# A change to a kernel

A Trainium2 kernel in raw Bass. Each change is traced through the code before it is run; then its result is given, and at the end why.

## The inputs

From the reference program:

~~~python
D_MODEL = 2048
BATCH = 1
SEQ = 256
DEPTH = 1
HEAD_DIM = 128
MIX_WIDTH = D_MODEL
A_WIDTH = MIX_WIDTH // 2
B_WIDTH = MIX_WIDTH - A_WIDTH
A_HEADS = A_WIDTH // HEAD_DIM
B_SUB_DIM = HEAD_DIM // 2
B_HEADS = B_WIDTH // (2 * B_SUB_DIM)
B_VDIM = 2 * B_SUB_DIM
IN_WIDTH = 3 * A_WIDTH + 3 * B_WIDTH
D_FF = 5632
ROPE_THETA = 500000.0
ROPE_FRACTION = 4
DILATED_PATTERNS = ((128, 1), (512, 4), (2048, 16))
Q_BLOCK = 128
EPS = 1e-6
kernel_name = "hybrid_dilated_diff_macaron_block"
_drawn_inputs = setup_inputs
def setup_inputs(seed: int = 0) -> dict:
    key = jax.random.key(seed)
    ks = jax.random.split(key, 20)
    f32 = jnp.float32
    def nrm(k, shape, scale):
        return jax.random.normal(k, shape, f32) * scale
    def gain(k, shape):
        return 1.0 + 0.02 * jax.random.normal(k, shape, f32)
    return {
        "x": jax.random.normal(ks[0], (BATCH, SEQ, D_MODEL), f32),
        "ffn1_norm": gain(ks[1], (DEPTH, D_MODEL)),
        "ffn1_w_in": nrm(ks[2], (DEPTH, D_MODEL, 2 * D_FF), D_MODEL ** -0.5),
        "ffn1_w_out": nrm(ks[3], (DEPTH, D_FF, D_MODEL), D_FF ** -0.5),
        "mix_norm": gain(ks[4], (DEPTH, D_MODEL)),
        "w_in": nrm(ks[5], (DEPTH, D_MODEL, IN_WIDTH), D_MODEL ** -0.5),
        "a_q_norm": gain(ks[6], (DEPTH, HEAD_DIM)),
        "a_k_norm": gain(ks[7], (DEPTH, HEAD_DIM)),
        "b_q_norm": gain(ks[8], (DEPTH, B_SUB_DIM)),
        "b_k_norm": gain(ks[9], (DEPTH, B_SUB_DIM)),
        "lambda_q1": nrm(ks[10], (DEPTH, B_SUB_DIM), 0.1),
        "lambda_k1": nrm(ks[11], (DEPTH, B_SUB_DIM), 0.1),
        "lambda_q2": nrm(ks[12], (DEPTH, B_SUB_DIM), 0.1),
        "lambda_k2": nrm(ks[13], (DEPTH, B_SUB_DIM), 0.1),
        "a_out_norm": gain(ks[14], (DEPTH, HEAD_DIM)),
        "b_out_norm": gain(ks[15], (DEPTH, B_VDIM)),
        "w_out": nrm(ks[16], (DEPTH, MIX_WIDTH, D_MODEL), MIX_WIDTH ** -0.5),
        "ffn2_norm": gain(ks[17], (DEPTH, D_MODEL)),
        "ffn2_w_in": nrm(ks[18], (DEPTH, D_MODEL, 2 * D_FF), D_MODEL ** -0.5),
        "ffn2_w_out": nrm(ks[19], (DEPTH, D_FF, D_MODEL), D_FF ** -0.5),
    }
def setup_inputs(seed=0):
    import zlib
    import numpy as np
    out = dict(_drawn_inputs(seed))
    spreads = {}
    factors = {'ffn1_norm': 4.724,
     'a_q_norm': 5.378,
     'a_k_norm': 5.477,
     'b_q_norm': 6.316,
     'b_k_norm': 5.483,
     'lambda_q1': 200.0,
     'a_out_norm': 99.676,
     'b_out_norm': 123.568,
     'ffn2_norm': 26.12,
     'lambda_q2': 59.568,
     'lambda_k2': 26.12}
    for name, (base, spread) in spreads.items():
        noise = np.random.default_rng([zlib.crc32(name.encode()), seed]).standard_normal(out[name].shape)
        drawn = base * np.exp(spread * noise) if base else spread * noise
        out[name] = __import__('jax').numpy.asarray(drawn.astype(out[name].dtype))
    for name, factor in factors.items():
        out[name] = (out[name] * factor).astype(out[name].dtype)
    return out
~~~

## The kernel

This version passes the check below. Parts that the changes do not touch are left out, as marked.

~~~python
from contextlib import ExitStack
import numpy as np
import concourse.bass as bass
from concourse import mybir
ALU = mybir.AluOpType
ACT = mybir.ActivationFunctionType
F32 = mybir.dt.float32
F32R = mybir.dt.float32r
I32 = mybir.dt.int32
AX_X = mybir.AxisListType.X
P = 128
SEQ = 256
TT = SEQ // P
# ... lines 14 to 17 left out
NC = 512
KT = 4
KD = D // P
# ... lines 21 to 29 left out
RAW = 4
RING = 4
UK = 2
PARTS_D = [KT] * (KD // KT)
# ... lines 34 to 38 left out
KS = 5
K_PLAIN = KD - 2 * KS
IN_LOOPS = FFN_ITERS - 1
IN_FIRST = 16
G0, G1, U0, U1, B11, B12, B21, B22, T1 = range(9)
# ... lines 44 to 48 left out
IN_SUMS = 5
# ... lines 50 to 59 left out
IN_ORDER = [unit for i in range(IN_LOOPS) for unit in loop_units(i)]
# ... lines 61 to 63 left out
LAST = {}
for v, (i, name, _, _, _) in enumerate(IN_ORDER):
    FIRST.setdefault((i, name), v)
    LAST[i, name] = v
# ... lines 68 to 79 left out
LONG_RAW = ((0, 0, 0), (0, 2, 0), (2, 0, 0), (TSLOT, 0, 1), (2, 2, 0), (1, 2, 0), (TSLOT, 0, 3), (1, 0, 2), (3, 0, 0),
            (3, 2, 0), (2, 0, 0), (0, 2, 4), (2, 2, 0), (3, 0, 0), (3, 2, 0))
SHORT_RAW = LONG_RAW[:X3] + ((3, 0, 0), (TSLOT, 0, 4), (3, 2, 0))
PERIODS = ((0, 0, (3, 4)), (0, 1, (6, 7)), (0, 2, (9, 10)), (1, 0, (0, 1)), (1, 1, (3,)), (1, 2, (4,)), (1, 3, (6,)))
N_LONG = 4
OUT_ENDS = OUT_FIRST + N_LONG * LONG + (len(PERIODS) - N_LONG) * SHORT
OUT_UNITS = OUT_ENDS + 8
END_SLOTS = (2, 0, 1, 3)
OUT_LANDED = [2 + len(PERIODS)] * 2 + [2 + len(PERIODS) + N_LONG] * 2
SUMS = IN_SUMS * IN_LOOPS + 4 * len(PERIODS)
# ... lines 90 to 93 left out
def out_source(v):
    if v < OUT_FIRST:
        return v // 2, v % 2 * UK, 1, 0
    if v >= OUT_ENDS:
        slot = END_SLOTS[(v - OUT_ENDS) // 2]
# ... lines 99 to 101 left out
    slot, k0, made = (LONG_RAW if m < N_LONG else SHORT_RAW)[w]
# ... lines 103 to 110 left out
UNIT = np.cumsum([0, UNITS_IN, OUT_UNITS, 2 * GROUPS * SEG, 8 * len(PARTS_D), UNITS_IN, OUT_UNITS]).tolist()
READS = np.cumsum([[0, 0, 0], [1, 0, 0], [2, 2, 0], [6, 6, 0], [1, 2, 1], [1, 0, 0], [2, 2, 0]], axis=0).tolist()
IN1, OUT1, QKV, PROJ, IN2, OUT2 = range(6)
# ... lines 114 to 136 left out
def hybrid_layer_kernel(nc, x, ffn1_norm, ffn1_w_in, ffn1_w_out, mix_norm, w_in, a_q_norm, a_k_norm, b_q_norm,
# ... lines 138 to 143 left out
    with ExitStack() as ctx:
# ... lines 145 to 161 left out
        h_hi = sb("h_hi", [P, KD, SEQ], F32R)
        h_lo = sb("h_lo", [P, KD, SEQ], F32R)
        w_hi = sb("w_hi", [P, RING, UK, NC], F32R)
        w_lo = sb("w_lo", [P, RING, UK, NC], F32R)
# ... lines 166 to 173 left out
        with ExitStack() as loaded:
            w_raw = sb("w_raw", [P, RAW, KT, NC], F32, loaded)
        with ExitStack() as sums:
            sb("w_plain", [P, RAW - 1, KT, NC], F32, sums)
            t_1 = sb("t_1", [P, KS, NC], F32, sums)
            b_11 = sb("b_11", [P, KS, NC], F32, sums)
            b_12 = sb("b_12", [P, KS, NC], F32, sums)
            b_21 = sb("b_21", [P, KS, NC], F32, sums)
            b_22 = sb("b_22", [P, KS, NC], F32, sums)
            s_hi = sb("s_hi", [P, 4, KT, P], F32R, sums)
            act_raw = sb("act_raw", [P, IN_LOOPS * KT, SEQ], F32, sums)
        sb("w_room", [P, RAW, KT, NC])
# ... lines 186 to 188 left out
        wide = act_raw[:, 0:2 * KS, :]
        s_raw = act_raw[:, 2 * KS:4 * KS, :].rearrange("p a s -> p (a s)").rearrange("p (f k s) -> p f k s", k=KS, s=P)
# ... lines 191 to 221 left out
        acc = [ctx.enter_context(nc.psum_tensor(f"acc{i}", [P, TT, NC], F32)) for i in range(2)]
        turn = [ctx.enter_context(nc.psum_tensor(f"turn{i}", [P, TT * NC], F32)) for i in range(2)]
# ... lines 224 to 230 left out
        banks = acc + [turn[1][:, :].rearrange("p (t n) -> p t n", n=NC)]
# ... lines 232 to 258 left out
        raw_landed = [sem(f"raw_landed{i}") for i in range(RAW)]
        hi_ready = sem("hi_ready")
        lo_ready = sem("lo_ready")
# ... lines 262 to 277 left out
        sum_ready = sem("sum_ready")
# ... lines 279 to 309 left out
        first_half = sem("first_half")
# ... lines 311 to 321 left out
        def in_raw(piece):
            if piece < B11:
                k0 = UK if piece == U1 else 0
                return w_raw[:, PIECE_SLOT[piece], k0:k0 + PIECE_K[piece][1], :]
            return {B11: b_11, B12: b_12, B21: b_21, B22: b_22, T1: t_1}[piece][:, :, :]
# ... lines 327 to 332 left out
        def tail():
            return [(SEG * (GROUPS - 1) + i, sum(TAIL[:i]), count) for i, count in enumerate(TAIL)]
# ... lines 335 to 337 left out
        def _(sp):
            def load(src, col, k0, count, slot, freed=None):
                if freed is not None:
                    sp.wait_ge(lo_ready, freed)
                sp.dma_start(w_raw[:, slot % RAW, 0:count, :],
                             src[:, k0:k0 + count, bass.ds(col, NC)]).then_inc(raw_landed[slot % RAW], 16)
            def load_chunk(src, col, parts, stage, p0, first=0, last=None):
                for j in range(first, len(parts) if last is None else last):
                    load(src, col, sum(parts[:j]), parts[j], j, 2 * (p0 + j - RAW + 1) + UNIT[stage])
            def load_first(src, s_in, first=0, last=2 * len(PARTS_D)):
                for n in range(first, last):
                    load(src, n // len(PARTS_D) * FF, n % len(PARTS_D) * KT, KT, n, UNIT[s_in] + 2 * (n - RAW + 1))
            def load_in(src, s_in, i, piece, freed=None):
                if freed is not None:
                    sp.wait_ge(lo_ready, UNIT[s_in] + IN_FIRST + freed + 1)
                elif piece < B11:
                    sp.wait_ge(lo_ready, UNIT[s_in] + 2 * (PIECE_SLOT[piece] + len(PARTS_D) + 1))
                elif s_in == IN2:
                    sp.wait_ge(units_used, UNIT[s_in])
                col = (i + 1) * NC + (piece in (U0, U1, B12, B22)) * FF
                if piece < B11:
                    k0, count = PIECE_K[piece]
                    landed = up_landed if piece == U1 else raw_landed[PIECE_SLOT[piece]]
                else:
                    k0, count = K_PLAIN + (KS if piece in (B21, B22) else 0), KS
                    landed = block_landed[piece - B11]
                sp.dma_start(in_raw(piece), src[:, k0:k0 + count, col:col + NC]).then_inc(landed, 16)
# ... lines 365 to 370 stand in the diff
                    load_in(src, s_in, i, U0, LAST[i - 1, "UC"])
                if later:
                    for piece, user in ((B12, "P7"), (B22, "P3"), (G0, "GB"), (G1, "GC"), (B21, "P4")):
                        load_in(src, s_in, i + 1, piece, LAST[i, user])
# ... lines 375 to 382 stand in the diff
                down = tiled(w2)
                for slot, user in ((0, "GB"), (1, "UA"), (2, "UC"), (3, "P4")):
                    load(down, slot // 2 * NC, slot % 2 * KT, KT, slot,
                         UNIT[s_in] + IN_FIRST + LAST[IN_LOOPS - 1, user] + 1)
                for m, (p, g, js) in enumerate(PERIODS[:N_LONG]):
                    at, prev = UNIT[s_out] + period_at(m), UNIT[s_out] + period_at(m) - LONG
                    a, b, j = 2 * p * NC, (2 * p + 1) * NC, S_BLOCKS[g] * KT
                    load(down, a, j, KT, 0, prev + Q4 + 1 if m else UNIT[s_out] + 2)
# ... lines 391 to 395 left out
                if gain is not None:
                    sp.wait_ge(act_ready, ROUNDS)
                    sp.wait_ge(s_raw_ready, S_GROUPS)
                    sp.dma_start(gain_row[:, :], gain.to_broadcast([P, D])).then_inc(gain_landed, 16)
# ... lines 400 to 406 left out
                for m in range(N_LONG, len(PERIODS)):
# ... lines 408 to 412 left out
                    sp.wait_ge(sum_ready, SUMS * n + IN_SUMS * IN_LOOPS + 4 * (m + 1))
# ... lines 414 to 416 left out
            gate_up1 = tiled(ffn1_w_in)
            half = NC // 2
            sp.dma_start(x_sb[:, :, 0:half], x_dram[:, :, 0:half]).then_inc(x_half_landed, 16)
            sp.dma_start(w_raw[:, 0, 0:UK, :], gate_up1[:, 0:UK, 0:NC]).then_inc(w_half_landed[0], 16)
            sp.dma_start(x_sb[:, :, half:NC], x_dram[:, :, half:NC]).then_inc(x_landed[0], 16)
            sp.dma_start(w_raw[:, 0, UK:KT, :], gate_up1[:, UK:KT, 0:NC]).then_inc(raw_landed[0], 16)
            for c in range(1, 4):
                cols = slice(c * NC, (c + 1) * NC)
                sp.dma_start(x_sb[:, :, cols], x_dram[:, :, cols]).then_inc(x_landed[c], 16)
                if c == 1:
                    sp.dma_start(w_raw[:, 1, 0:UK, :], gate_up1[:, KT:KT + UK, 0:NC]).then_inc(w_half_landed[1], 16)
                    sp.dma_start(w_raw[:, 1, UK:KT, :], gate_up1[:, KT + UK:2 * KT, 0:NC]).then_inc(raw_landed[1], 16)
# ... lines 429 to 441 stand in the diff
                sp.dma_start(dst, gain.to_broadcast([P, gain.shape[1]])).then_inc(const_landed, 16)
            for n, gain in enumerate((a_q_norm, a_k_norm)):
                sp.dma_start(gain_col[:, n:n + 1], gain.rearrange("o d -> d o")).then_inc(const_landed, 16)
            for n, gain in enumerate((b_q_norm, b_k_norm)):
                for c in range(2):
                    sp.dma_start(gain_col[SUB * c:SUB * (c + 1), TT + n:TT + n + 1],
                                 gain.rearrange("o d -> d o")).then_inc(const_landed, 16)
            for n, vec in enumerate((lambda_q1, lambda_k1, lambda_q2, lambda_k2)):
                sp.dma_start(lam_in[:, n, :], vec.to_broadcast([P, SUB])).then_inc(const_landed, 16)
            for piece in (G1, U1, U0):
                load_in(gate_up1, IN1, 0, piece)
            ffn(ffn1_w_in, ffn1_w_out, IN1, OUT1, mix_norm)
            qkv_w = tiled(w_in)
            for g in range(GROUPS):
                base = (GROUP_AT[g] // 2) * 3 * (D // 2) + (GROUP_AT[g] % 2) * NC
                for kind in range(3):
                    if g == 0 and kind == 0:
                        for slot, units in ((0, 4), (1, 6), (2, 6), (3, 8)):
                            load(qkv_w, base, KT * slot, KT, slot, UNIT[OUT1] + OUT_ENDS + units)
                    else:
                        load_chunk(qkv_w, base + kind * (D // 2), PARTS_D, QKV, SEG * g + 4 * kind)
                if g == 0:
                    sp.wait_ge(units_used, UNIT[QKV])
                    sp.dma_start(mask[:, :, :], consts[:, P:P + TT * SEQ]
                                 .rearrange("p (t s) -> p t s", t=TT)).then_inc(mask_landed, 16)
            sp.wait_ge(rows_ready, ROWS[R_MIX] - UNREADY)
            sp.dma_start(gain_row[:, :], ffn2_norm.to_broadcast([P, D])).then_inc(gain_landed, 16)
            proj_w = tiled(w_out)
            for n, (c, j) in enumerate(PROJ_ORDER):
                load(proj_w, c * NC, GROUP_AT[j] * KT, KT, n, 2 * (n - RAW + 1) + UNIT[PROJ])
            ffn(ffn2_w_in, ffn2_w_out, IN2, OUT2, None)
            for c in range(3):
                wait_read(sp, OUT2, c)
                sp.dma_start(out_dram[:, :, c * NC:(c + 1) * NC],
                             x_sb[:, :, c * NC:(c + 1) * NC]).then_inc(stored, 16)
            for t in range(TT):
                sp.wait_ge(last_rows, t + 1)
                sp.dma_start(out_dram[:, t, 3 * NC:4 * NC], x_sb[:, t, 3 * NC:4 * NC]).then_inc(stored, 16)
            sp.wait_ge(stored, 80)
# ... lines 481 to 498 stand in the diff
                    if split is not None and v % 2 == 0:
                        pe.wait_ge(turn_split, splits(split + v // 2 + 1))
                    k0, count = unit_k(parts, v)
                    unit(u0 + v, k0, count, lhs, bank, (v == 0,) * TT, (v == 2 * len(parts) - 1,) * TT)
            def bank_wait(stage, b, uses):
                if not isinstance(uses, int) or READS[stage][b] + uses:
                    pe.wait_ge(bank_free[b], uses + READS[stage][b])
            def turn_rows(r, buf, split, pair=None, copied=None):
# ... lines 507 to 512 left out
                for k in range(4):
                    for t in range(TT):
                        mm = nc.tensor.transpose(turn4[pair][:, k, t * P:(t + 1) * P],
                                                 rows[:, buf, t, k * P:(k + 1) * P], ident)
                mm.then_inc(rows_turned, 1)
            def turn_x(c, pair, ks):
                for k in ks:
                    for t in range(TT):
                        at = c * NC + k * P
                        mm = nc.tensor.transpose(turn4[pair][:, k, t * P:(t + 1) * P], x_sb[:, t, at:at + P], ident)
                return mm
            def turn_norm(c, split):
                pe.wait_ge(x_landed[c], 16)
                if split:
                    pe.wait_ge(turn_split, split)
                turn_x(c, xg_at[c], range(4)).then_inc(rows_turned, 1)
# ... lines 529 to 559 stand in the diff
                return lambda k: tuple(a[:, k0 + k, t * P:(t + 1) * P] for a in h)
            def sum_of(n):
                def part(k):
                    if k < KT:
                        return s_hi[:, n - 1, k, :], s_lo[:, n - 1, k, :]
                    return s_hi_more[:, n - 1, :], s_lo_more[:, n - 1, :]
                return part
            def early_pass(v, w, lhs, kks, start=False):
                for kk in kks:
                    k = UK * v + kk
                    for t in range(TT):
                        mm = nc.tensor.matmul(acc[0][:, t, :], lhs[:, k, t * P:(t + 1) * P], w[:, v, kk, :],
                                              start=start and kk == 0, stop=False)
                return mm
            def early_unit(v, split, count):
                pe.wait_ge(hi_ready, v + 1)
                early_pass(v, w_hi, h_hi, range(UK))
                pe.wait_ge(split, count)
                early_pass(v, w_hi, h_lo, range(UK))
                pe.wait_ge(lo_ready, v + 1)
                early_pass(v, w_lo, h_hi, range(UK)).then_inc(units_used, 1)
            def first_unit():
                pe.wait_ge(half_hi, 1)
                pe.wait_ge(first_hi, 1)
                early_pass(0, w_hi, h_hi, range(1), True)
                pe.wait_ge(x_landed[0], 16)
                turn_x(0, xg_at[0], range(2, 4)).then_inc(rows_turned, 1)
                pe.wait_ge(hi_ready, 1)
                early_pass(0, w_hi, h_hi, range(1, UK))
                pe.wait_ge(half_split, 1)
                early_pass(0, w_hi, h_lo, range(UK))
                pe.wait_ge(first_split, 1)
                early_pass(0, w_lo, h_hi, range(1))
                pe.wait_ge(lo_ready, 1)
                early_pass(0, w_lo, h_hi, range(1, UK)).then_inc(units_used, 1)
            def hidden_first(s_in, r0):
                u0 = UNIT[s_in]
                bank_wait(s_in, 0, 0)
                if s_in == IN1:
# ... lines 599 to 615 left out
            def hidden(s_in, i, r0, n):
                done = IN_LOOPS * n + i
                up = i > 0
                if i == 0 and s_in == IN2:
# ... lines 620 to 633 left out
                form(s_in, i, "P2", block_of(1, 0), banks[0][:, 0, :], False, False)
                turn_rows(r0 + i, 0, splits(r0), None, r0 + i)
                form(s_in, i, "P6", sum_of(2), partial[0], False, True)
                pe.wait_ge(turn_hi, r0 + i + 1)
                form(s_in, i, "P7", sum_of(3), product[6], True, True)
                pe.wait_ge(c12_seeded, done + 1)
                form(s_in, i, "P3", sum_of(4), banks[1][:, 0, :], False, False)
                pe.wait_ge(u3_seeded, done + 1)
                for name in ("GA", "GB", "GC"):
                    plain_unit(s_in, i, name, 0)
                form(s_in, i, "P4", block_of(1, 1), banks[0][:, 1, :], False, True)
            def hidden_last(s_in, n):
                pe.wait_ge(c22_seeded, IN_LOOPS * (n + 1))
# ... lines 647 to 659 stand in the diff
                return tuple(a[:, k0:k0 + UK, t * P:(t + 1) * P] for a in act)
            def out_sum(g, f):
                return tuple(a[:, 4 * g + f - 1, :].rearrange("p (k s) -> p k s", s=P) for a in h)
            def period(s_out, n, m):
                p, g, js = PERIODS[m]
                u0 = UNIT[s_out] + period_at(m)
                j = S_BLOCKS[g]
                begin, end = g == 0, m in (N_LONG - 2, len(PERIODS) - 1)
                opens, closes = m == N_LONG - 1, m == N_LONG - 2
                rounds = ROUNDS * n + 1
                def plain(w, jj, half, bank, start=False, stop=(False, False)):
                    unit(u0 + w, KT * jj + UK * half, UK, act, bank, (False, start), stop)
# ... lines 672 to 680 left out
                out_form(u0 + Q2, out_block(j, 1, 0), banks[0][:, 0, :], opens, False)
# ... lines 682 to 692 left out
                out_form(u0 + Q3, out_sum(g, 4), banks[1][:, 0, :], opens, False)
# ... lines 694 to 697 left out
                if m >= N_LONG:
                    plain(X3, js[0], 0, 1)
                    out_form(u0 + SHORT_Q4, out_block(j, 1, 1), banks[0][:, 1, :], False, False)
# ... lines 701 to 707 left out
                out_form(u0 + Q4, out_block(j, 1, 1), banks[0][:, 1, :], False, closes)
# ... lines 709 to 737 left out
            def turn_qk(u):
# ... lines 739 to 742 left out
                for a in range(2):
                    for t in range(TT):
                        mm = nc.tensor.transpose(qk_turn[:, a, t * P:(t + 1) * P],
                                                 qkv[:, g % 2, a, t, n * HD:(n + 1) * HD], ident)
                mm.then_inc(qk_turned, 1)
            def scores(u):
# ... lines 749 to 753 left out
                for c in range(subs):
                    part = slice(c * width, (c + 1) * width)
                    for t in range(TT):
                        mm = nc.tensor.matmul(score[:, c, t, :], qk_t[part, 0, t * P:(t + 1) * P],
                                              qk_t[part, 1, :], start=True, stop=True)
                mm.then_inc(scored, 1)
            def turn_weights(u):
                pe.wait_ge(weights_ready, u + 1)
                src = weights if u < B_HEADS else probs[:, 0]
                for kt in range(TT):
                    for t in range(TT):
                        mm = nc.tensor.transpose(w_turn[:, kt, t * P:(t + 1) * P],
                                                 src[:, t, kt * P:(kt + 1) * P], ident)
                mm.then_inc(w_turned, 1)
            def values(u):
# ... lines 769 to 773 left out
                for t in range(TT):
                    for kt in range(TT):
                        mm = nc.tensor.matmul(head_acc[:, t, :], w_t[:, kt, t * P:(t + 1) * P],
                                              qkv[:, g % 2, 2, kt, n * HD:(n + 1) * HD],
                                              start=kt == 0, stop=kt == TT - 1)
                mm.then_inc(head_done, 1)
            def attention_step(s):
# ... lines 781 to 793 left out
                if turned_at(s):
# ... lines 795 to 797 left out
                    for k in range(4):
                        for t in range(TT):
                            mm = nc.tensor.transpose(turn4[0][:, k, t * P:(t + 1) * P],
                                                     rows[:, g % 2, t, k * P:(k + 1) * P], ident)
                    mm.then_inc(rows_turned, 1)
            def project(n):
                c, j = PROJ_ORDER[n // 2]
                v = 2 * j + n % 2
                bank, before = place(PROJ, c)
                if v == 0 and bank < 2:
                    bank_wait(PROJ, bank, before)
# ... lines 809 to 813 left out
                unit(UNIT[PROJ] + n, k0, count, (mix_hi, mix_lo), bank, (v == 0,) * TT, (v == UNITS_D - 1,) * TT)
# ... lines 815 to 824 left out
            ffn(IN1, OUT1, ROWS[R_FFN1], 0, False)
# ... lines 826 to 845 left out
            ffn(IN2, OUT2, ROWS[R_FFN2], 1, True)
        @block.scalar
        def _(act):
            def split_hi(stage, first, last, parts):
                for v in range(first, last):
                    u = UNIT[stage] + v
                    count = unit_k(parts, v % (2 * len(parts)))[1]
                    slot = v // 2 % RAW
                    act.wait_ge(raw_landed[slot], (LANDED[stage][slot] + v // 2 // RAW + 1) * 16)
                    if u >= RING:
                        act.wait_ge(units_used, u - RING + 1)
                    k0 = v % 2 * UK
                    nc.scalar.activation(w_hi[:, u % RING, 0:count, :], w_raw[:, slot, k0:k0 + count, :],
                                         ACT.Copy).then_inc(hi_ready, 1)
            def split_in_hi(s_in, n, first, last):
                for v in range(first, last):
                    i, name, piece, k0, count = IN_ORDER[v]
                    u = UNIT[s_in] + IN_FIRST + v
                    sums, done = SUMS * n + IN_SUMS * i, IN_LOOPS * n + i + 1
                    if name == "P5":
                        act.wait_ge(sum_ready, sums + 1)
                    elif name == "P7":
                        act.wait_ge(sum_ready, sums + (3 if k0 else 2))
                    elif name == "P6":
                        act.wait_ge(sum_ready, sums + (5 if k0 else 4))
                    elif name == "P4":
                        act.wait_ge(full_sum_landed[1 if k0 else 0], 16 * done)
                    elif piece == U1:
                        act.wait_ge(up_landed, 16 * done)
                    elif piece < B11:
                        act.wait_ge(raw_landed[PIECE_SLOT[piece]], (LANDED[s_in][PIECE_SLOT[piece]] + 2 + i + 1) * 16)
                    else:
                        act.wait_ge(block_landed[piece - B11], 16 * done)
                    act.wait_ge(units_used, u - RING + 1)
                    nc.scalar.activation(w_hi[:, u % RING, 0:count, :], in_raw(piece)[:, k0:k0 + count, :],
                                         ACT.Copy).then_inc(hi_ready, 1)
            def split_out_hi(s_out, n, first, last):
                for v in range(first, last):
                    u = UNIT[s_out] + v
                    slot, k0, landed, made = out_source(v)
                    if made:
                        act.wait_ge(sum_ready, SUMS * n + IN_SUMS * IN_LOOPS + made)
                    else:
                        act.wait_ge(raw_landed[slot], (LANDED[s_out][slot] + landed) * 16)
                    act.wait_ge(units_used, u - RING + 1)
                    src = t_raw if slot == TSLOT else w_raw[:, slot, k0:k0 + UK, :]
                    nc.scalar.activation(w_hi[:, u % RING, :, :], src, ACT.Copy).then_inc(hi_ready, 1)
# ... lines 893 to 895 left out
            def scale_hi(c, ks, done):
                for k in ks:
                    s = nc.scalar.activation(h_hi[:, 4 * c + k, :], turn4[xg_at[c]][:, k, :], ACT.Copy,
# ... lines 899 to 910 left out
            def seed_p1(s_in, n, i):
# ... lines 912 to 915 left out
                act.wait_ge(units_used, UNIT[s_in] + IN_FIRST + LAST[i, "P1"] + 1)
                nc.scalar.activation(acc[0][:, 0, :], partial[0], ACT.Copy).then_inc(p1_seeded, 1)
            def copy_u2(s_in, n, i):
                act.wait_ge(units_used, UNIT[s_in] + IN_FIRST + LAST[i, "P6"] + 1)
# ... lines 920 to 936 left out
            def round_sums(n, g):
                act.wait_ge(s_raw_ready, S_GROUPS * n + 2 + g)
                nc.scalar.activation(h_hi[:, 4 * g:4 * g + 4, :], s_out_rows, ACT.Copy).then_inc(s_hi_ready, 1)
            def copy_m1(s_out, n, p, m):
                if p:
                    act.wait_ge(s_ready, S_GROUPS * (n + 1))
                else:
                    act.wait_ge(sum_ready, SUMS * n + IN_SUMS * IN_LOOPS + 4 * (m + 1))
                act.wait_ge(units_used, UNIT[s_out] + period_at(m) + Q1 + 1)
                nc.scalar.activation(rows[:, p, 0, :], product[1], ACT.Copy).then_inc(m1_copied, 1)
            def silu(s_in, n, i):
                act.wait_ge(units_used, UNIT[s_in] + IN_FIRST + LAST[i, "P4"] + 1)
# ... lines 949 to 1151 left out
            nc.scalar.activation(w_hi[:, 0, 0, :], w_raw[:, 0, 0, :], ACT.Copy).then_inc(first_hi, 1)
            nc.scalar.activation(w_hi[:, 0, 1, :], w_raw[:, 0, 1, :], ACT.Copy).then_inc(hi_ready, 1)
            act.wait_ge(rows_turned, 1)
            scale_hi(0, range(2, 4), turn_hi)
            split_hi(IN1, 1, 2, PARTS_D)
# ... lines 1157 to 1159 left out
            nc.scalar.activation(w_hi[:, 2, :, :], w_raw[:, 1, 0:UK, :], ACT.Copy).then_inc(hi_ready, 1)
            split_hi(IN1, 3, 4, PARTS_D)
# ... lines 1162 to 1165 left out
            split_hi(IN1, 4, 5, PARTS_D)
            scale_norm(2)
            ffn(IN1, OUT1, ROWS[R_FFN1], 0, lambda: act.wait_ge(x_landed[3], 16), False)
            for g in range(GROUPS):
                for j in range(SEG):
# ... lines 1171 to 1180 left out
                    if g == 0 and j == 1:
                        turn_split_hi(ROWS[R_NORMX] + 3, h_hi, 12, xg_at[3])
# ... lines 1183 to 1191 left out
            for v in range(sum(TAIL) + 4, 2 * len(PROJ_ORDER) + 4):
# ... lines 1193 to 1196 left out
                if v - 4 in XG_TURN:
                    c = XG_TURN[v - 4]
                    turn_split_hi(ROWS[R_NORM2] + c, h_hi, 4 * c, 0)
            ffn(IN2, OUT2, ROWS[R_FFN2], 1, lambda: wait_read(act, PROJ, 3), True)
        @block.vector
        def _(dve):
# ... lines 1203 to 1207 left out
            def split_lo(stage, first, last, parts):
                for v in range(first, last):
                    count = unit_k(parts, v % (2 * len(parts)))[1]
                    dve.wait_ge(hi_ready, UNIT[stage] + v + 1)
                    k0 = v % 2 * UK
                    slot = (UNIT[stage] + v) % RING
                    nc.vector.tensor_tensor(w_lo[:, slot, 0:count, :], w_raw[:, v // 2 % RAW, k0:k0 + count, :],
                                            w_hi[:, slot, 0:count, :].bitcast(F32),
                                            ALU.subtract).then_inc(lo_ready, 1)
            def split_in_lo(s_in, first, last):
                for v in range(first, last):
                    _, _, piece, k0, count = IN_ORDER[v]
                    u = UNIT[s_in] + IN_FIRST + v
                    dve.wait_ge(hi_ready, u + 1)
                    nc.vector.tensor_tensor(w_lo[:, u % RING, 0:count, :], in_raw(piece)[:, k0:k0 + count, :],
                                            w_hi[:, u % RING, 0:count, :].bitcast(F32), ALU.subtract).then_inc(lo_ready, 1)
            def split_out_lo(s_out, first, last):
                for v in range(first, last):
                    u = UNIT[s_out] + v
                    slot, k0, _, _ = out_source(v)
                    dve.wait_ge(hi_ready, u + 1)
                    src = t_raw if slot == TSLOT else w_raw[:, slot, k0:k0 + UK, :]
                    nc.vector.tensor_tensor(w_lo[:, u % RING, :, :], src, w_hi[:, u % RING, :, :].bitcast(F32),
                                            ALU.subtract).then_inc(lo_ready, 1)
            def weight_sum(o, a, b, op):
                nc.vector.tensor_tensor(o, a, b, op).then_inc(sum_ready, 1)
# ... lines 1234 to 1238 left out
            def scale_lo(c, ks, done):
                for k in ks:
                    at = 4 * c + k
                    s = nc.vector.scalar_tensor_tensor(h_lo[:, at, :], turn4[xg_at[c]][:, k, :], norm_col[:, at:at + 1],
                                                       h_hi[:, at, :].bitcast(F32), ALU.mult, ALU.subtract)
# ... lines 1244 to 1247 left out
            def inverse_root(y, src, width, done=None, count=0):
# ... lines 1249 to 1253 left out
                for step in range(3):
                    link(nc.vector.tensor_tensor(square, y, y, ALU.mult))
                    link(nc.vector.scalar_tensor_tensor(square, square, -0.5, mean, ALU.mult, ALU.mult))
                    last = nc.vector.scalar_tensor_tensor(y, square, 1.5, y, ALU.add, ALU.mult)
                    if step < 2 or done is None:
                        link(last)
                    else:
                        last.then_inc(done, 1)
# ... lines 1262 to 1285 left out
            def first_sum(s_in, n, i):
                done = IN_LOOPS * n + i
                dve.wait_ge(lo_ready, UNIT[s_in] + IN_FIRST + (LAST[i - 1, "P6"] + 1 if i else 0))
                dve.wait_ge(block_landed[B11 - B11], 16 * (done + 1))
                dve.wait_ge(block_landed[B12 - B11], 16 * (done + 1))
# ... lines 1291 to 1294 left out
            def third_sum(n, i, k0, k1):
                dve.wait_ge(block_landed[B22 - B11], 16 * (IN_LOOPS * n + i + 1))
                dve.wait_ge(sum_ready, SUMS * n + IN_SUMS * i + 1)
                weight_sum(b_12[:, k0:k1, :], b_22[:, k0:k1, :], b_12[:, k0:k1, :], ALU.add)
            def second_sum(s_in, i, k0, k1):
                dve.wait_ge(lo_ready, UNIT[s_in] + IN_FIRST + LAST[i, "P5"] + 1)
# ... lines 1301 to 1306 left out
            def make_u3(s_in, n, i):
                dve.wait_ge(units_used, UNIT[s_in] + IN_FIRST + LAST[i, "P7"] + 1)
# ... lines 1309 to 1313 left out
            def gate(s_in, n, i):
                dve.wait_ge(units_used, UNIT[s_in] + IN_FIRST + LAST[i, "UC"] + 1)
# ... lines 1316 to 1318 left out
            def hidden(s_in, i, n):
                if i:
                    split_in_lo(s_in, LAST[i - 1, "P4"] + 1, FIRST[i - 1, "UA"])
                    third_sum(n, i, 0, UK)
                    split_in_lo(s_in, FIRST[i - 1, "UA"], LAST[i - 1, "UA"] + 1)
                    third_sum(n, i, UK, KS)
                else:
                    third_sum(n, i, 0, UK)
                    split_in_lo(s_in, LAST[i, "P1"] + 1, FIRST[i, "P5"] + 1)
                    third_sum(n, i, UK, KS)
                split_in_lo(s_in, FIRST[i, "P5"] + (i == 0), LAST[i, "P5"] + 2)
                second_sum(s_in, i, 0, UK)
                split_in_lo(s_in, LAST[i, "P5"] + 2, LAST[i, "P5"] + 3)
                second_sum(s_in, i, UK, KS)
                if i:
                    split_in_lo(s_in, LAST[i, "P5"] + 3, LAST[i - 1, "UC"] + 4)
                    gate(s_in, n, i - 1)
                    split_in_lo(s_in, LAST[i - 1, "UC"] + 4, LAST[i, "P6"] + 4)
# ... lines 1337 to 1345 stand in the diff
                split_in_lo(s_in, FIRST[i, "P4"], LAST[i, "P4"] + 1)
            def hidden_last(s_in, s_out, n):
                i = IN_LOOPS - 1
                split_in_lo(s_in, FIRST[i, "UA"], FIRST[i, "UC"])
                round_act(n, 0)
                split_in_lo(s_in, FIRST[i, "UC"], LAST[i, "UC"] + 1)
                split_out_lo(s_out, 0, 3)
                gate(s_in, n, i)
                round_act(n, 1)
                split_out_lo(s_out, 3, 4)
            def activation_wide(first, last):
                to, k = slice(KS * first, KS * last), slice(K_PLAIN + KS * first, K_PLAIN + KS * last)
                link(nc.vector.tensor_tensor(wide[:, to, :], h_hi[:, k, :].bitcast(F32), h_lo[:, k, :].bitcast(F32),
                                             ALU.add))
                return [wide[:, KS * half:KS * (half + 1), t * P:(t + 1) * P] for half in range(2) for t in range(TT)]
# ... lines 1361 to 1379 left out
            def split_out_sums(n, g):
                dve.wait_ge(s_hi_ready, S_GROUPS * n + 2 + g)
                k = slice(4 * g, 4 * g + 4)
                nc.vector.tensor_tensor(h_lo[:, k, :], s_out_rows, h_hi[:, k, :].bitcast(F32),
# ... lines 1384 to 1389 left out
            def update_x(stage, c, units):
                dve.wait_ge(units_used, UNIT[stage] + units)
                bank = place(stage, c)[0]
                for t in range(TT):
                    o = x_sb[:, t, c * NC:(c + 1) * NC]
                    by = 1.0 if stage == PROJ else half_rstd[:, t:t + 1]
                    s = nc.vector.scalar_tensor_tensor(o, banks[bank][:, t, :], by, o, ALU.mult, ALU.add)
                s.then_inc(bank_free[bank], 1)
                wait_read(dve, stage, c)
            def ffn(s_in, s_out, r0, n, final):
                if n == 0:
# ... lines 1401 to 1403 left out
                    dve.wait_ge(turn_split, 3)
                    activation_wide(0, 1)
                    split_lo(s_in, 7, 8, PARTS_D)
                    dve.wait_ge(turn_split, 4)
                    blocks = activation_wide(1, 2)
                    split_lo(s_in, 8, 10, PARTS_D)
                    signed_sums(s_raw, *blocks)
                    split_lo(s_in, 10, 11, PARTS_D)
# ... lines 1412 to 1418 stand in the diff
                    norm_factor(2 * n)
                    split_lo(s_in, 8, 10, PARTS_D)
                    blocks = activation_wide(0, 2)
                    split_lo(s_in, 10, 11, PARTS_D)
                    signed_sums(s_raw, *blocks)
# ... lines 1424 to 1436 stand in the diff
                bank = place(stage, c)[0]
                for t in range(TT):
                    if t == 0:
                        dve.wait_ge(first_half, 1)
                    else:
                        dve.wait_ge(units_used, UNIT[stage] + OUT_UNITS)
                    o = x_sb[:, t, c * NC:(c + 1) * NC]
                    nc.vector.scalar_tensor_tensor(o, banks[bank][:, t, :], half_rstd[:, t:t + 1], o,
                                                   ALU.mult, ALU.add).then_inc(last_rows, 1)
            def begin_products(s_out, n, m, x1):
                u0, at = period_at(m), UNIT[s_out] + period_at(m)
                made = SUMS * n + IN_SUMS * IN_LOOPS + 4 * m
# ... lines 1449 to 1452 left out
                if m > N_LONG:
                    dve.wait_ge(lo_ready, at - SHORT + SHORT_Q4 + 1)
# ... lines 1455 to 1461 left out
                dve.wait_ge(sum_ready, made + 1)
                weight_sum(b_12, b_22, b_12, ALU.subtract)
                dve.wait_ge(lo_ready, at + Q5 + 1)
                weight_sum(t_raw, b_22, t_raw, ALU.subtract)
                split_out_lo(s_out, u0 + Q3, u0 + X3)
                dve.wait_ge(sum_ready, made + 3)
            def long_period(s_out, n, m, x1, x5, x6, x7, x8):
# ... lines 1469 to 1471 left out
                dve.wait_ge(lo_ready, at + Q2 + 1)
# ... lines 1473 to 1482 left out
            def short_period(s_out, n, m):
                u0, at = period_at(m), UNIT[s_out] + period_at(m)
                begin_products(s_out, n, m, nothing)
                dve.wait_ge(lo_ready, at + Q6 + 1)
# ... lines 1487 to 1490 left out
            def down(s_out, r0, n, final):
                r = r0 + FFN_ITERS
                done = 8 * n
                def add_m6(p, m):
# ... lines 1495 to 1499 left out
                    if p:
                        dve.wait_ge(lo_ready, u0 + SHORT_Q4 + 1)
# ... lines 1502 to 1550 left out
                if not final:
# ... lines 1552 to 1556 left out
                    turn_split_lo(r, h_hi, h_lo, 0, xg_at[0])
                    split_out_lo(s_out, OUT_ENDS + 5, OUT_ENDS + 7)
                    turn_split_lo(r + 1, h_hi, h_lo, 4, xg_at[1])
# ... lines 1560 to 1563 left out
                    turn_split_lo(r + 2, h_hi, h_lo, 8, xg_at[2])
# ... lines 1565 to 1572 left out
            def lambda_sums():
                dve.wait_ge(const_landed, 16 * 17)
                pairs = lam_in[:, :, :].rearrange("p (n two) d -> p n two d", two=2)
                link(nc.vector.tensor_tensor(lam_prod[:, :, :], pairs[:, :, 0, :], pairs[:, :, 1, :], ALU.mult))
                nc.vector.tensor_reduce(lam[:, 0:2], lam_prod[:, :, :], AX_X, ALU.add).then_inc(lam_sums, 1)
                link(nc.vector.tensor_scalar(g_bo, g_bo, 1.0 - LAMBDA_INIT, None, ALU.mult))
# ... lines 1579 to 1631 left out
            def norm_heads(g, first=0, last=HEADS_C):
                dve.wait_ge(head_copied, HEADS_C * g + last)
                inverse_root(head_rstd[:, TT * first:TT * last], head_ss[:, TT * first:TT * last], HD)
                for n in range(first, last):
# ... lines 1636 to 1640 left out
                if last == HEADS_C:
# ... lines 1642 to 1664 left out
            nc.vector.tensor_tensor(w_lo[:, 0, 0, :], w_raw[:, 0, 0, :], w_hi[:, 0, 0, :].bitcast(F32),
                                    ALU.subtract).then_inc(first_split, 1)
            dve.wait_ge(hi_ready, 1)
            nc.vector.tensor_tensor(w_lo[:, 0, 1, :], w_raw[:, 0, 1, :], w_hi[:, 0, 1, :].bitcast(F32),
                                    ALU.subtract).then_inc(lo_ready, 1)
            dve.wait_ge(turn_hi, 1)
            scale_lo(0, range(2, 4), turn_split)
            split_lo(IN1, 1, 2, PARTS_D)
# ... lines 1673 to 1720 left out
        def _(pool):
# ... lines 1722 to 1726 left out
            def full_sums(s_in, n):
                for i in range(IN_LOOPS):
                    pool.wait_ge(lo_ready, UNIT[s_in] + IN_FIRST + LAST[i, "P2"] + 1)
                    pool.wait_ge(sum_ready, SUMS * n + IN_SUMS * (i + 1))
# ... lines 1731 to 1784 left out
~~~

## The check

Each version is built for the chip and then run in the instruction-level simulator with its race detector on. The run must end, and the outputs must be finite and agree with the reference within bounds. A version can fail by a data race, a semaphore race, a deadlock, NaN or inf, wrong values, a read of memory that it has not written, or a refusal by the build. The simulator fills memory that was never written with NaN and refuses most reads of bytes that still belong to an earlier tile.

## Change 1, to the kernel above

~~~diff
--- before.py
+++ after.py
@@ -365,6 +365,8 @@
             def load_loop(src, s_in, i):
                 later = i + 1 < IN_LOOPS
                 if later:
+                    if i == 0:
+                        sp.wait_ge(sum_ready, (SUMS if s_in == IN2 else 0) + 1)
                     load_in(src, s_in, i + 1, B11, LAST[i, "P1"])
                 if i:
                     load_in(src, s_in, i, U1, LAST[i - 1, "UA"])
@@ -375,8 +377,11 @@
             def ffn(w1, w2, s_in, s_out, gain):
                 gate_up = tiled(w1)
                 if s_in == IN2:
-                    load_first(gate_up, s_in)
-                    for piece in (B11, B12, B22, B21, G0, G1, U1, U0):
+                    load_first(gate_up, s_in, 0, RAW + 2)
+                    for piece in (B11, B12, B22, B21):
+                        load_in(gate_up, s_in, 0, piece)
+                    load_first(gate_up, s_in, RAW + 2)
+                    for piece in (G0, G1, U1, U0):
                         load_in(gate_up, s_in, 0, piece)
                 for i in range(IN_LOOPS):
                     load_loop(gate_up, s_in, i)
@@ -429,13 +434,12 @@
                 else:
                     load(gate_up1, 0, KT * c, KT, c)
             load_first(gate_up1, IN1, RAW, RAW + 2)
-            for piece in (B11, B12):
+            load_in(gate_up1, IN1, 0, B11)
+            load_first(gate_up1, IN1, RAW + 2, RAW + 3)
+            load_in(gate_up1, IN1, 0, B12)
+            load_first(gate_up1, IN1, RAW + 3)
+            for piece in (B22, B21, G0):
                 load_in(gate_up1, IN1, 0, piece)
-            load_first(gate_up1, IN1, RAW + 2, RAW + 3)
-            for piece in (B22, B21):
-                load_in(gate_up1, IN1, 0, piece)
-            load_first(gate_up1, IN1, RAW + 3)
-            load_in(gate_up1, IN1, 0, G0)
             sp.dma_start(cst[:, P:P + N_ROPE], consts[:, P + TT * SEQ:N_CONST]).then_inc(const_landed, 16)
             for gain, dst in ((a_q_norm, g_aq), (a_k_norm, g_ak), (a_out_norm, g_ao), (b_out_norm, g_bo),
                               (b_q_norm, g_bq), (b_k_norm, g_bk)):
@@ -481,18 +485,20 @@
         @block.tensor
         def _(pe):
             def unit(u, k0, count, lhs, bank, first, last, halves=False):
-                pe.wait_ge(lo_ready, u + 1)
                 slot = u % RING
+                pe.wait_ge(hi_ready, u + 1)
                 for kk in range(count):
                     for t in range(TT):
-                        hi, lo = (a[:, k0 + kk, t * P:(t + 1) * P] for a in lhs)
-                        o = banks[bank][:, t, :]
-                        nc.tensor.matmul(o, hi, w_hi[:, slot, kk, :], start=first[t] and kk == 0, stop=False)
-                        nc.tensor.matmul(o, hi, w_lo[:, slot, kk, :], start=False, stop=False)
-                        mm = nc.tensor.matmul(o, lo, w_hi[:, slot, kk, :], start=False,
-                                              stop=last[t] and kk == count - 1)
-                        if halves and kk == count - 1 and t == 0:
-                            mm.then_inc(first_half, 1)
+                        for n, a in enumerate(lhs):
+                            nc.tensor.matmul(banks[bank][:, t, :], a[:, k0 + kk, t * P:(t + 1) * P], w_hi[:, slot, kk, :],
+                                             start=first[t] and kk == 0 and n == 0, stop=False)
+                pe.wait_ge(lo_ready, u + 1)
+                for t in range(TT):
+                    for kk in range(count):
+                        mm = nc.tensor.matmul(banks[bank][:, t, :], lhs[0][:, k0 + kk, t * P:(t + 1) * P],
+                                              w_lo[:, slot, kk, :], start=False, stop=last[t] and kk == count - 1)
+                    if halves and t == 0:
+                        mm.then_inc(first_half, 1)
                 mm.then_inc(units_used, 1)
             def chunk(parts, u0, vs, lhs, bank, split=None):
                 for v in vs:
@@ -529,31 +535,35 @@
             h, act = (h_hi, h_lo), (act_hi, act_lo)
             def plain_unit(s_in, i, name, bank, stop=False):
                 u = UNIT[s_in] + IN_FIRST + FIRST[i, name]
-                pe.wait_ge(lo_ready, u + 1)
                 slot = u % RING
                 k0 = PLAIN[name][3]
+                pe.wait_ge(hi_ready, u + 1)
                 for kk in range(UK):
                     for t in range(TT):
-                        hi, lo = (a[:, k0 + kk, t * P:(t + 1) * P] for a in h)
-                        o = banks[bank][:, t, :]
-                        nc.tensor.matmul(o, hi, w_hi[:, slot, kk, :], start=False, stop=False, skip_group_check=True)
-                        nc.tensor.matmul(o, hi, w_lo[:, slot, kk, :], start=False, stop=False, skip_group_check=True)
-                        mm = nc.tensor.matmul(o, lo, w_hi[:, slot, kk, :], start=False, stop=stop and kk == UK - 1,
+                        for a in h:
+                            nc.tensor.matmul(banks[bank][:, t, :], a[:, k0 + kk, t * P:(t + 1) * P], w_hi[:, slot, kk, :],
+                                             start=False, stop=False, skip_group_check=True)
+                pe.wait_ge(lo_ready, u + 1)
+                for kk in range(UK):
+                    for t in range(TT):
+                        mm = nc.tensor.matmul(banks[bank][:, t, :], h_hi[:, k0 + kk, t * P:(t + 1) * P],
+                                              w_lo[:, slot, kk, :], start=False, stop=stop and kk == UK - 1,
                                               skip_group_check=True)
                 mm.then_inc(units_used, 1)
             def form(s_in, i, name, lhs, o, start, stop):
                 for v in range(FIRST[i, name], LAST[i, name] + 1):
                     u = UNIT[s_in] + IN_FIRST + v
-                    pe.wait_ge(lo_ready, u + 1)
                     slot = u % RING
                     k0, count = IN_ORDER[v][3:]
+                    pe.wait_ge(hi_ready, u + 1)
                     for kk in range(count):
-                        hi, lo = lhs(k0 + kk)
-                        last = stop and k0 + kk == KS - 1
-                        nc.tensor.matmul(o, hi, w_hi[:, slot, kk, :], start=start and k0 + kk == 0, stop=False,
-                                         skip_group_check=True)
-                        nc.tensor.matmul(o, hi, w_lo[:, slot, kk, :], start=False, stop=False, skip_group_check=True)
-                        mm = nc.tensor.matmul(o, lo, w_hi[:, slot, kk, :], start=False, stop=last, skip_group_check=True)
+                        for n, a in enumerate(lhs(k0 + kk)):
+                            nc.tensor.matmul(o, a, w_hi[:, slot, kk, :], start=start and k0 + kk == 0 and n == 0,
+                                             stop=False, skip_group_check=True)
+                    pe.wait_ge(lo_ready, u + 1)
+                    for kk in range(count):
+                        mm = nc.tensor.matmul(o, lhs(k0 + kk)[0], w_lo[:, slot, kk, :], start=False,
+                                              stop=stop and k0 + kk == KS - 1, skip_group_check=True)
                     mm.then_inc(units_used, 1)
             def block_of(half, t):
                 k0 = K_PLAIN + half * KS
@@ -647,13 +657,14 @@
                 for name in ("UA", "UB", "UC"):
                     plain_unit(s_in, IN_LOOPS - 1, name, 1, name == "UC")
             def out_form(u, lhs, o, start, stop):
+                slot = u % RING
+                pe.wait_ge(hi_ready, u + 1)
+                for kk in range(UK):
+                    for n, a in enumerate(lhs):
+                        nc.tensor.matmul(o, a[:, kk, :], w_hi[:, slot, kk, :], start=start and kk == 0 and n == 0, stop=False)
                 pe.wait_ge(lo_ready, u + 1)
-                slot = u % RING
                 for kk in range(UK):
-                    hi, lo = (a[:, kk, :] for a in lhs)
-                    nc.tensor.matmul(o, hi, w_hi[:, slot, kk, :], start=start and kk == 0, stop=False)
-                    nc.tensor.matmul(o, hi, w_lo[:, slot, kk, :], start=False, stop=False)
-                    mm = nc.tensor.matmul(o, lo, w_hi[:, slot, kk, :], start=False, stop=stop and kk == UK - 1)
+                    mm = nc.tensor.matmul(o, lhs[0][:, kk, :], w_lo[:, slot, kk, :], start=False, stop=stop and kk == UK - 1)
                 mm.then_inc(units_used, 1)
             def out_block(j, half, t):
                 k0 = KT * j + UK * half
@@ -1337,9 +1348,9 @@
                 else:
                     split_in_lo(s_in, LAST[i, "P5"] + 3, LAST[i, "P6"] + 4)
                 seed_c12(n, i)
-                split_in_lo(s_in, LAST[i, "P6"] + 4, LAST[i, "P7"] + 4)
+                split_in_lo(s_in, LAST[i, "P6"] + 4, LAST[i, "P7"] + 3)
                 make_u3(s_in, n, i)
-                split_in_lo(s_in, LAST[i, "P7"] + 4, LAST[i, "GC"] + 1)
+                split_in_lo(s_in, LAST[i, "P7"] + 3, LAST[i, "GC"] + 1)
                 seed_c22(n, i)
                 if i + 1 < IN_LOOPS:
                     first_sum(s_in, n, i + 1)
@@ -1412,7 +1423,6 @@
                     norm_factor(2 * n)
                     split_lo(s_in, 11, 16, PARTS_D)
                     split_sums(n)
-                    lambda_sums()
                 else:
                     split_lo(s_in, 4, 8, PARTS_D)
                     turn_split_lo(r0 - 1, h_hi, h_lo, 12, 0)
@@ -1424,13 +1434,15 @@
                     split_lo(s_in, 11, 12, PARTS_D)
                     split_sums(n)
                     split_lo(s_in, 12, 16, PARTS_D)
+                split_in_lo(s_in, 0, 3)
                 first_sum(s_in, n, 0)
-                split_in_lo(s_in, 0, 3)
                 dve.wait_ge(bank_free[0], READS[s_in][0] + 1)
                 dve.wait_ge(units_used, UNIT[s_in] + 2 * UNITS_D)
                 nc.vector.tensor_tensor(rows[:, 0, :, :], acc[1][:, :, :], rows[:, 0, :, :], ALU.mult).then_inc(rows_ready, 1)
                 for i in range(IN_LOOPS):
                     hidden(s_in, i, n)
+                    if n == 0 and i == 0:
+                        lambda_sums()
                 hidden_last(s_in, s_out, n)
                 down(s_out, r0, n, final)
             def last_update(stage, c):
~~~

### Trace

1. Hunks in order.
 - `load_loop`: SP gains a wait on `sum_ready` at i == 0, before B11 of loop 1.
 - SP `ffn` for IN2: the four B loads move between `load_first` n = 5 and n = 6.
 - SP start of IN1: B12 moves after n = 6; B22 and B21 move after n = 7.
 - PE `unit`, `plain_unit`, `form`, `out_form`: a `w_hi` pass on `hi_ready`, then a `w_lo` pass on `lo_ready`. They touch the acc and turn banks, the `w_hi`/`w_lo` ring and `first_half`.
 - DVE `hidden`: `make_u3` runs one unit earlier.
 - DVE `ffn`: `lambda_sums` moves after hidden(0), and `first_sum(…, 0)` moves behind `split_in_lo(s_in, 0, 3)`.

2. Does the added wait cover the moved `first_sum`? It reads b_11 and b_12. KS = 5 gives P1 three units (2, 2, 1), v = 0..2. The B11 load for loop 1 waits `lo_ready` ≥ UNIT+16+LAST[0,"P1"]+1 = UNIT+19. In the old order that implied `first_sum`; in the new one it does not. The new wait is `sum_ready` ≥ 1 for IN1 and SUMS+1 for IN2. All printed increments of `sum_ready` come from DVE's `weight_sum`. The first one of pass n follows SUMS·n earlier ones, so the threshold names exactly this sum. For i ≥ 1, `first_sum(s_in, n, i + 1)` stands at the end of hidden(i), before any P1 `lo` of i+1, so the `lo_ready` wait still implies it. B12 for loop 1 waits on P7, whose `hi` needs `sum_ready` ≥ 2 or 3, which is later than the first sum.

3. Can SP hang there? Before that wait SP has issued B11, B12, B22, B21, G0, G1, U1 and U0 of loop 0. `first_sum(0)` needs `lo_ready` ≥ UNIT+16 and B11 and B12 landed. Ahead of it DVE now needs `hi` of v = 0..2. ACT's v = 2 waits `units_used` ≥ UNIT+18-3 = UNIT+15, so units up to 14 must be used, and their lows are already made. The next P5 `hi` waits `sum_ready` ≥ 1, and DVE reaches that sum without needing the `hi`. No cycle appears.

4. Where does t_1 lie? `w_plain` spans three slots, so t_1 begins on `w_raw` slot 3, which n = 7 fills for units 14 and 15. `first_sum(0)` waits `lo_ready` ≥ UNIT+16, and each low waits for its high, so both readers of slot 3 are done. The later position only adds distance.

5. Load order. In IN2, n = 5 waits `lo_ready` ≥ UNIT+4, then the B loads wait `units_used` ≥ UNIT[IN2]. The PE reaches that by finishing PROJ, for which every load is already issued. n = 6 and n = 7 then wait UNIT+6 and UNIT+8. The b tensors extend past the `w_raw` room, so they can alias attention buffers. The B loads formerly stood behind UNIT+8. DVE runs `split_lo(s_in, 4, 8, PARTS_D)` with nothing between those units, so the DVE ordering lost among those units is only those splits. ACT's work there is left out. In IN1, n = 6 and n = 7 wait UNIT+6 and UNIT+8, which need no B piece, and `third_sum` waits `block_landed` for B22. That order is live.

6. PE weights. `hi_ready` counts one per unit: unit 0 is counted on its second half and DVE already uses u+1 as its test. So `hi_ready` ≥ u+1 names the right `w_hi` slot u % 4. Reuse of the slot waits `units_used` ≥ u-3, and that increment is on the last `w_lo` matmul. The Trainium skill (TensorE) states that matmuls start and complete in program order, so the increment covers the earlier `w_hi` pass. DVE overwrites `w_lo` only after the new `hi`, which carries the same wait.

7. Does accumulation survive? In `unit`, start is true only for kk == 0, n == 0, once per t. Each t is NC·4 = 2048 bytes, one bank, so a start for t = 1 does not clear t = 0. `form` starts only at k0+kk == 0, and its `stop` falls on the final low matmul of the last unit (k0+kk == 4). Products per k are still hi·hi, lo·hi and hi·lo, only reordered; an fp32 rounding change is small.

8. `first_half`: the low loop now runs t outside kk, so after the last kk of t = 0 nothing more writes that bank. `last_update` reads t = 0 while PE writes t = 1 in a different bank. The second half waits `units_used`, so no collision arises.

9. The early pass reads the second lhs member before `lo_ready`. Which lows depended on that wait? `h_lo` in chunks: `chunk` waits `turn_split` at each even v when split is given. `s_lo`: `split_sums` precedes `first_sum` on DVE in both branches. P5's `hi` on ACT waits `sum_ready` ≥ sums+1, and PE then waits that `hi_ready`. So the chain `split_sums` → `first_sum` → ACT → PE holds for P5, and P6, P7 and P3 follow it on PE. P1, P2 and P4 read h blocks, which the first chunk had consumed.

10. Out stage: act_lo comes from `round_act` on DVE, before `split_out_lo(s_out, 0, 3)`. The old `lo_ready` implied the rounding; `hi_ready` does not. `period` computes `rounds = ROUNDS * n + 1` and `act_ready` exists, which points to an explicit PE wait, but its lines are left out. `out_sum` reads `h_lo` from `split_out_sums`; an `s_ready` semaphore exists, and its PE waits are also left out. The same holds for `mix_lo` in `project`. These stay open; no missing wait is shown.

11. PE may also enter a bank earlier, so seeds matter. P3 waits `c12_seeded`, GA waits `u3_seeded`, and `hidden_last` waits `c22_seeded`. Is P4 exposed? DVE makes P4's low after `seed_c22`, so the old wait implied that seed. P4 writes banks[0][:, 1, :], where GA to GC have been accumulating since `u3_seeded`, before `seed_c22`. A `seed_c22` touching that bank would already have met GA's writes. P7 follows `turn_hi`, a count that ACT's `scale_hi` also raises. The turned rows go to `act_raw`; that copy is left out.

12. `make_u3` waits for P7's last unit used. DVE has by then split through LAST P7+2, so PE has every low through P7. The remaining waits before P7's end (`splits`, `turn_hi`) do not need u3. The third unit of P3 gets its low later, and `make_u3` does not wait for it. No cycle.

13. `lambda_sums` waits `const_landed` ≥ 272. The printed loads number 1+6+2+4+4 = 17, all issued before the SP loops, so the wait ends. Would ACT wait `lam_sums` before feeding hidden(0)? That would hang, since DVE needs `hi_ready` there. ACT's consumer is left out. The lambda is needed by head combination in attention, well after hidden(0), and `lam_in` is not reloaded in the printed lines.

14. Weighing. The one order the moves plainly broke, B11 overwriting b_11 under `first_sum`, is closed by the new `sum_ready` wait. The riskiest new access is the early read of low operands by PE. `s_lo` is closed by `act.wait_ge(sum_ready, sums + 1)`. The act, sum and mix operands in the out and projection stages rest on unseen waits and would be a data race if absent. A `lam_sums` wait placed early on ACT would be a hang. Neither is shown, so a pass is expected.

Verdict before the run: it passes the check (chance of passing: 73 in 100).

### Result

The version passed the check. It also gave the right result on a Trainium2 chip.

## Why change 1 passed

A near version failed with a data race:

~~~text
RaceCondition: Single-core race (core 0)
WRITE(b_11) without proper synchronization with prior op READ(b_11) which is DVE instruction #59, but this WRITE is only synchronized with DVE instructions through #58. The current op is SDMA packets on HWDGE queue of SP (qSPDynamicHW) engines 0,1,2,3,4,5,6,7,8,9,10,11,12,13,14,15 (#40 on engine 0).
Prior Instruction I-14803 : DVE TensorTensor wait:S[block_landed1]>=16 out=[dt.float32@t_1_set:[[2560, 128], [1, 2560]]] in=[dt.float32@b_12_set:[[2560, 128], [1, 2560]], dt.float32@b_11_set:[[2560, 128], [1, 2560]]] op=AluOpType.add  update:S[sum_ready]++1
[cut]
~~~

From that version to this one:

~~~diff
--- before.py
+++ after.py
@@ -366,4 +366,6 @@
                 later = i + 1 < IN_LOOPS
                 if later:
+                    if i == 0:
+                        sp.wait_ge(sum_ready, (SUMS if s_in == IN2 else 0) + 1)
                     load_in(src, s_in, i + 1, B11, LAST[i, "P1"])
                 if i:
~~~

The easiest place to break was the reload of `b_11`. The change moves `first_sum(s_in, n, 0)` behind `split_in_lo(s_in, 0, 3)`. SP loads B11 of loop 1 after `lo_ready` reaches UNIT + IN_FIRST + `LAST[0, "P1"]` + 1, which is UNIT + 19. DVE makes the lows of P1 in that `split_in_lo` call. With the sum first, that count also proved that the sum had read `b_11`; with the sum last, it proves only that the lows were made.

The added `sp.wait_ge(sum_ready, (SUMS if s_in == IN2 else 0) + 1)` restores the order. It stands before the B11 load, and its threshold is met by the first sum of the pass, the one that reads `b_11`.

The near version lacks only that wait. Its message names WRITE(b_11) by an SP DMA against READ(b_11) by DVE #59, a TensorTensor add of `b_12` and `b_11` into `t_1` that increments `sum_ready`. The write was ordered only through DVE #58, likely the last low of P1. For later loops `first_sum(s_in, n, i + 1)` still precedes the next P1 lows, so the old wait suffices there.

The rule comes from the code and the message: a semaphore count orders only the work in front of its increment.

The trace in hindsight. The forecast was right. Step 2 decided it: it recounted UNIT+19, saw that the moved sum had left that count, and closed the gap with the new `sum_ready` wait. The near version's message confirms that pair. The numbers recounted, among them 272 from 1+6+2+4+4 = 17 loads and `units_used` ≥ UNIT+15, hold. Step 10 is incomplete: only `round_act(n, 0)` stands before `split_out_lo(s_out, 0, 3)`, while `round_act(n, 1)` follows it and precedes `split_out_lo(s_out, 3, 4)`, so the old `lo_ready` waits of out units 0 to 2 implied only the first rounding. Steps 10, 11 and 13 rested partly on left-out lines: the PE waits for `act_lo`, the sums and `mix_lo`, the seed and turn copies, and the ACT consumer of `lam_sums`. Step 5 left ACT's work out too. The pass settles those doubts for the simulator, and the chip run gave the right result.

To carry over. When a reader is moved behind the increments that a loader waits on, recount what that wait still proves for the buffer the loader overwrites, the first loop trip apart from the later ones.
